# A change to a kernel

A Trainium2 kernel in raw Bass. Each change is traced through the code before it is run; then its result is given, and at the end why.

## The inputs

From the reference program:

~~~python
D_MODEL = 1024
BATCH = 1
SEQ = 256
DEPTH = 2
HEAD_DIM = 64
MIX_WIDTH = D_MODEL
MOBA_HEADS = 6
MLSTM_HEADS = 4
SWA_Q_HEADS = 6
SWA_KV_HEADS = 2
MOBA_WIDTH = MOBA_HEADS * HEAD_DIM
MLSTM_WIDTH = MLSTM_HEADS * HEAD_DIM
SWA_Q_WIDTH = SWA_Q_HEADS * HEAD_DIM
SWA_KV_WIDTH = SWA_KV_HEADS * HEAD_DIM
MOBA_BLOCK = 256
MOBA_TOPK = 3
MOBA_Q_CHUNK = 64
MLSTM_CHUNK = 64
CONV_WIDTH = 4
SWA_WINDOW = 128
ROPE_THETA = 10000.0
D_FF = 4 * D_MODEL
NORM_EPS = 1e-6
IN_SPLITS = (MOBA_WIDTH, MOBA_WIDTH, MOBA_WIDTH, SWA_Q_WIDTH, SWA_KV_WIDTH, SWA_KV_WIDTH, 2 * MLSTM_WIDTH, MLSTM_WIDTH, MLSTM_WIDTH, MLSTM_HEADS, MLSTM_HEADS)
IN_WIDTH = sum(IN_SPLITS)
GRID_W = 64
CTX_LEN = 256
N_Q_HEADS = 8
N_KV_HEADS = 2
GQA_GROUP = N_Q_HEADS // N_KV_HEADS
ATTN_WIDTH = N_Q_HEADS * HEAD_DIM
KV_WIDTH = N_KV_HEADS * HEAD_DIM
CONV_GROUPS = 4
CONV_WIDTH_2 = CONV_GROUPS * 64
CONV_K = 3
FOURIER_GROUPS = 4
FOURIER_GROUP_DIM = 64
N_BRANCHES = 3
D_FF_2 = 4 * D_MODEL
Q_BLOCK = 128
def setup_inputs(seed=0):
    out = dict(first_inputs(seed))
    for name, value in second_inputs(seed + 1).items():
        if name != "x":
            out[name + "_2"] = value
    return out
def setup_inputs(seed=0):
    import zlib
    import numpy as np
    out = dict(_drawn_inputs(seed))
    spreads = {}
    factors = {'conv_b': 4.109,
     'igate_b': 41.654,
     'mlstm_norm': 4.577,
     'moba_q_norm': 8.0,
     'moba_k_norm': 8.0,
     'swa_q_norm': 8.0,
     'swa_k_norm': 8.0,
     'swa_sinks': 3.645,
     'ctx_2': 8.0,
     'c_ctx_2': 3.045,
     'b_mod_2': 4.688,
     'g_norm1_2': 4.441,
     'g_norm2_2': 3.526,
     'g_q_2': 8.0,
     'g_k_2': 8.0}
    for name, (base, spread) in spreads.items():
        noise = np.random.default_rng([zlib.crc32(name.encode()), seed]).standard_normal(out[name].shape)
        drawn = base * np.exp(spread * noise) if base else spread * noise
        out[name] = __import__('jax').numpy.asarray(drawn.astype(out[name].dtype))
    for name, factor in factors.items():
        out[name] = (out[name] * factor).astype(out[name].dtype)
    return out
~~~

## The kernel

This version passes the check below. Parts that the changes do not touch are left out, as marked.

~~~python
from contextlib import ExitStack
from itertools import islice
import numpy as np
import concourse.bass as bass
from concourse import mybir
F32 = mybir.dt.float32
F32R = mybir.dt.float32r
ALU = mybir.AluOpType
ACT = mybir.ActivationFunctionType
AX_X = mybir.AxisListType.X
P = 128
D = 1024
KT = D // P
S = 256
NT = S // P
DEPTH = 2
DH = 64
# ... lines 18 to 34 left out
QH, KVH = 8, 2
RAW_N, HL_N = 6, 4
CW = 2048
SPLIT_LEAD = 3
N1 = 12 + 4 + 32
GR1 = 11
UC1 = 18
# ... lines 42 to 47 stand in the diff
class Slot:
    made = 0
    def __init__(self, c, groups, step=1):
        self.c, self.here, self.step, self.n = c, groups > 0, step, 2 * groups
# ... lines 52 to 69 left out
class Pass:
    def __init__(self, p):
        self.p, self.layer, self.stream = p, (0, 0, 1)[p], (1, 0, 0)[p]
# ... lines 73 to 89 left out
        self.mlp = DEPTH + p
        self.qk = p + mini
        self.att = 16 * p
# ... lines 93 to 99 stand in the diff
MT_BANK = (1, 0, 1)
PASSES = []
for _p in range(3):
# ... lines 103 to 110 left out
        self.q, self.stream = q, 1 if mini else q.stream
# ... lines 112 to 115 left out
K_ID, K_ONE, K_TRI = 0, 128, 256
# ... lines 117 to 122 left out
def shape_constants():
# ... lines 124 to 138 left out
    cols = np.tile(np.arange(64, dtype=np.float32)[:, None] * inv2, (S // 64, 1))
# ... lines 140 to 157 left out
def build(nc, a, out):
    with ExitStack() as ctx:
        at = [16512]
        def sb(name, shape, dt=F32, where=None):
            size = 4 * int(np.prod(shape[1:]))
            offset = at[0] if where is None else where
            if where is None:
                at[0] += (size + 31) // 32 * 32
            return nc.alloc_sbuf_tensor_at(name, shape, dt, offset=offset)
        def sem(name):
            return ctx.enter_context(nc.semaphore(name))
        at_raw = at[0]
        RAW = sb("RAW", [P, RAW_N, CW])
        HI = sb("HI", [P, HL_N, CW], F32R)
        LO = sb("LO", [P, RAW_N, CW], F32R, at_raw)
        X = sb("X", [P, NT, D])
        at_ah = at[0]
        AH = sb("AH", [P, KT, S], F32R)
        AL = sb("AL", [P, KT, S], F32R)
        at_yn = at[0]
# ... lines 178 to 184 left out
        PM = sb("PM", [P, 2, 512])
        at_pt = at[0]
        PTS = sb("PTS", [P, 2, 512])
        CT = sb("CT", [P, K_W])
        PAR = sb("PAR", [P, 256])
        MOD = sb("MOD", [P, DEPTH, 48, 2])
# ... lines 191 to 198 left out
        SSQ = sb("SSQ", [P, 2, NT])
# ... lines 200 to 204 left out
        NB = sb("NB", [P, MOBA_H + SWA_H, 2])
        SUM = sb("SUM", [P, MOBA_H + SWA_H, 2])
# ... lines 207 to 217 left out
        NM2 = sb("NM2", [P, QH, 2])
        SM2 = sb("SM2", [P, QH, 2])
        RN2 = sb("RN2", [P, QH, 2])
# ... lines 221 to 237 left out
        SG = sb("SG", [P, 4, S], F32, at_ptm)
        SO = sb("SO", [P, NT, ML_H * DH], F32, at_ptm)
        HIDH = sb("HIDH", [P, 2, 4, S], F32R, at_z)
        HIDL = sb("HIDL", [P, 2, 4, S], F32R, at_z + 8192)
        GA = sb("GA", [P, NT, 3 * D], F32, at_z)
        ZN = sb("ZN", [P, NT, 1024], F32, at_z + 24576)
        M2 = sb("M2", [P, NT, D], F32, at_z + 24576)
        A12 = sb("A12", [P, 2, 2, S], F32, at_yn)
        YT = sb("YT", [P, QH // 2, S], F32, at_yn + 4096)
        UB = sb("UB", [P, 3, 2, S], F32, at_pm)
        TM = sb("TM", [P, 2, 512], F32, at_pt)
        DGB = sb("DGB", [P, 8, P], F32, at_z)
        at_end = at[0]
        at[0] = at_scratch
        CTX = sb("CTX", [P, NT, D])
        QK2 = sb("QK2", [P, NT, 12, DH])
        at_qt2 = at[0]
        QT2 = sb("QT2", [P, 4, S])
        KTB = sb("KTB", [P, 2, 2 * S])
        VB = sb("VB", [P, 2 * NT, P])
        GTB = sb("GTB", [P, D], F32, at_qt2)
# ... lines 259 to 264 left out
        IDM = CT[:, K_ID:K_ID + P]
        ONES = CT[:, K_ONE:K_ONE + P]
        TRI = CT[:, K_TRI:K_TRI + P]
        PS = ctx.enter_context(nc.psum_tensor("PS", [P, 8, 512], F32))
# ... lines 269 to 274 left out
        s_used = sem("chunk_used")
        s_gfree = sem("group_evacuated")
        s_ufree = sem("ubank_evacuated")
# ... lines 278 to 344 left out
        s_qc2 = sem("qk2_transposed_copied")
# ... lines 346 to 351 left out
        s_yl = sem("branches_low")
        s_s2 = sem("scores2")
        s_n2 = sem("row_max2")
        s_x2 = sem("exp2_done")
        s_r2 = sem("exp2_sum_inverted")
        s_e2 = sem("probs2_scaled")
        s_ath = sem("attention_high")
        s_atl = sem("attention_low")
        s_t2 = sem("probs2_transposed")
        s_p2 = sem("probs2_copied")
        s_o2 = sem("head2_output")
        s_oe2 = sem("head2_output_copied")
        s_bg = sem("merge_step_done")
        s_mf = sem("merge_bank_free")
# ... lines 366 to 374 left out
        s_gt = sem("gate_rows")
# ... lines 376 to 440 left out
        def scaled_by(e):
            return norm_scale(e.q, 0, e.stream)
# ... lines 443 to 451 stand in the diff
        @block.sync
        def _(sp):
            sp.dma_start(X[:, :, :], a["x"][0].rearrange("(t p) d -> p t d", p=P)).then_inc(s_xin, 16)
            def load(c, src, kt, n):
                if c >= RAW_N:
                    sp.wait_ge(s_used, c - RAW_N + 1 + HL_N)
                if c == 1:
                    sp.wait_ge(s_cst, 16 * N_CONST)
                dst = RAW[:, c % RAW_N, 0:kt * n].rearrange("p (a n) -> p a n", a=kt)
                sp.dma_start(dst, src).then_inc(s_raw[c % RAW_N], 16)
            n_row = [0]
            def rows(dst, src):
                sp.dma_start(dst, src.partition_broadcast(P)).then_inc(s_row, 16)
# ... lines 465 to 515 left out
        def _(act):
            def cast(dst, src):
                return nc.scalar.copy(dst, src)
# ... lines 519 to 555 left out
            def sum_squares(src, free=None, m=NO_SLOT, junk=YN):
                for half in range(2):
# ... lines 558 to 561 left out
                    cols = slice(512 * half, 512 * half + 512)
                    for t in range(NT):
                        out = YN[:, t, cols] if junk is YN else junk[:, 2 * (NT * half + t):2 * (NT * half + t) + 2, :]
                        last = nc.scalar.activation(out, src[:, t, cols], ACT.Square, scale=D ** -0.5,
                                                    accum_out=SSQ[:, half, t:t + 1])
                last.then_inc(s_ss, 1)
            def high(n, scale=None, shift=None, steps=range(4)):
                for s in steps:
                    act.wait_ge(s_tp, n + s - steps[0] + 1)
                    dst = AH[:, 2 * s:2 * s + 2, :].rearrange("p a n -> p (a n)")
# ... lines 572 to 576 left out
                    for j in range(2):
                        last = nc.scalar.activation(out[:, 256 * j:256 * j + 256],
                                                    PS[:, 6 + s % 2, 256 * j:256 * j + 256], ACT.Identity,
                                                    scale=scale(2 * s + j),
# ... lines 581 to 624 left out
            for l in range(DEPTH):
                L = LAYERS[l]
                c0, g0, u0, t0, h0 = L.c_in, GR1 * l, UC1 * l, 3 * l, 12 * l
# ... lines 628 to 683 left out
                def exps(pair):
                    for h in (2 * pair, 2 * pair + 1):
                        act.wait_ge(s_nb, h0 + h + 1)
                        nc.scalar.activation(PM[:, h % 2, 0:128], PM[:, h % 2, 0:128], ACT.Exp, scale=ISC,
                                             bias=NB[:, h, 0:1], accum_out=SUM[:, h, 0:1])
                        nc.scalar.activation(PM[:, h % 2, 128:384], PM[:, h % 2, 128:384], ACT.Exp, scale=ISC,
                                             bias=NB[:, h, 1:2], accum_out=SUM[:, h, 1:2]).then_inc(s_e, 1)
# ... lines 691 to 697 left out
                def rows_kept(j):
                    act.wait_ge(s_used, L.m_o.c + 2 * j + 2 + HL_N)
                    cast(ROWS4[:, j, :], PS[:, 3, :]).then_inc(s_mrow, 1)
# ... lines 701 to 708 left out
                act.wait_ge(s_gfree, g0 + 8)
# ... lines 710 to 716 left out
                act.wait_ge(s_gfree, g0 + 9)
# ... lines 718 to 723 left out
                cast(QK[:, :, NQK + 1, :], QK[:, :, NQK - 2, :]).then_inc(s_qsw, 1)
# ... lines 725 to 737 left out
                nc.scalar.activation(SKE[:, :, :], SKE[:, :, :], ACT.Exp).then_inc(s_sko, 1)
# ... lines 739 to 747 left out
                act.wait_ge(s_used, L.c_o + 2 + 1 + HL_N)
                high(4 * t0 + 8, gain, steps=(0, 1))
                ahead(L.c_o + 3)
                act.wait_ge(s_used, L.c_o + 3 + 1 + HL_N)
# ... lines 752 to 761 stand in the diff
                    last = nc.scalar.activation(dg[:, k, :], IDM, ACT.Identity,
                                                scale=MOD[:, q.layer, M_GT[n] + k, q.stream:q.stream + 1])
                last.then_inc(s_dgb, 1)
            def gate_rows(n, banks, factor):
                act.wait_ge(s_gt, n + 1)
                for j in range(2):
                    last = nc.scalar.activation(GTB[:, 512 * j:512 * j + 512], PS[:, banks[j], :], ACT.Identity,
                                                scale=factor)
                last.then_inc(s_gtc, 1)
# ... lines 771 to 786 left out
            def tile_squares(q, t, R):
                for half in range(2):
                    act.wait_ge(s_mx, 4 * q.p + 2 * t + half + 1)
                    cols = slice(512 * half, 512 * half + 512)
                    last = nc.scalar.activation(YN[:, t, cols], R[:, t, cols], ACT.Square, scale=D ** -0.5,
                                                accum_out=SSQ[:, half, t:t + 1])
# ... lines 793 to 798 stand in the diff
                    copy_group(0, q.c - 1, ZN[:, :, N_K:1024], 256)
                    act.wait_ge(s_gfree, q.g + 2)
                    cast(VB[:, 2:4, :], ZN[:, :, N_V:1024])
# ... lines 802 to 809 left out
                if q.mini:
                    act.wait_ge(s_qk2, q.qk)
                    cast(QK2[:, :, 10, :], QK2[:, :, 9, :])
                    cast(QK2[:, :, 11, :], QK2[:, :, 8, :]).then_inc(s_qw2, 1)
                rows_out(q.m_in, q.mod_banks)
                qt0 = 3 * q.p + (1 if q.mini else 0)
                for k in range(19):
                    ahead(q.ck(k))
                    if MOD_K < k <= MOD_K + q.m_o.n and k % 2:
                        j = (k - MOD_K) // 2 - 1
                        act.wait_ge(s_used, q.m_o.at(2 * j + 1) + 1 + HL_N)
                        cast(ROWS[:, j % 2, :], PS[:, 3, :]).then_inc(s_mrow, 1)
                    if k == 18:
                        act.wait_ge(s_yc, q.p + 1)
                        act.wait_ge(s_fyc, q.p + 1)
                        act.wait_ge(s_used, q.ck(17) + 1 + HL_N)
                        cast(AH[:, 0:2, :], YC[:, :, :])
                        cast(AH[:, 2:4, :], YF[:, :, :]).then_inc(s_yh, 1)
                    if k == 0 and not q.mini:
                        act.wait_ge(s_gfree, q.g + 2)
                    if k < 3:
# ... lines 831 to 837 stand in the diff
                        copy_group(1, q.ck(k), ZN[:, :, N_Q:N_K], 512)
                    if k == 6:
                        copy_group(0, q.ck(k), ZN[:, :, N_K:1024], 256)
                        act.wait_ge(s_gfree, g0 + 3 + 2)
                        nc.scalar.activation(QK2[:, :, 0:10, :].rearrange("p t h d -> p t (h d)"), ZN[:, :, N_Q:N_V],
                                             ACT.Square).then_inc(s_sq2, 1)
                        cast(VB[:, 2 * q.stream:2 * q.stream + 2, :], ZN[:, :, N_V:1024])
                        act.wait_ge(s_fa, q.p + 1)
                        for j in range(2):
                            last = cast(A12[:, j, :, :].rearrange("p a n -> p (a n)"), PS[:, 6 + j, :])
                        last.then_inc(s_fac, 1)
# ... lines 849 to 860 stand in the diff
                        cast(QK2[:, :, 11, :], QK2[:, :, 8, :]).then_inc(s_qw2, 1)
                        for j in range(2):
# ... lines 863 to 896 stand in the diff
                ahead(q.ck(22))
                ahead(q.c_o)
# ... lines 899 to 910 left out
            for half in range(2):
                act.wait_ge(s_gfree, LP.g + GR2 - 1 + half + 2)
                cols = slice(512 * half, 512 * half + 512)
                act.dma_start(out[0].rearrange("(t p) d -> p t d", p=P)[:, :, cols], X[:, :, cols]).then_inc(s_out, 16)
            act.wait_ge(s_out, 32)
        @block.vector
        def _(dve):
# ... lines 918 to 922 left out
            tt, ts, stt = nc.vector.tensor_tensor, nc.vector.tensor_scalar, nc.vector.scalar_tensor_tensor
# ... lines 924 to 934 left out
            def norm(n, m, src):
                dve.wait_ge(s_ss, n + 1)
                stt(MS[:, 0:2], SSQ[:, 0, :], EPS, SSQ[:, 1, :], ALU.add, ALU.add).then_inc(s_ms, 1)
# ... lines 938 to 941 left out
            def low(n, scale=None, shift=None, steps=range(4)):
                for s in steps:
# ... lines 944 to 946 left out
                    dve.wait_ge(s_thi, n + s - steps[0] + 1)
# ... lines 948 to 965 left out
            def add_group(c, half, res=X, gate=None, g=None, var=None):
                dve.wait_ge(s_used, c + 1 + HL_N)
                cols = slice(512 * half, 512 * half + 512)
# ... lines 969 to 1003 left out
            def mlp(q, c, u, m, later=None):
                e = EARLY.get(q)
                for i in range(4):
                    for j in range(8):
# ... lines 1008 to 1018 left out
                        if j < 4:
                            cols = 2 * (j % 2)
# ... lines 1021 to 1041 left out
            for l in range(DEPTH):
                L = LAYERS[l]
# ... lines 1044 to 1218 left out
                tt(SKE[:, :, :], NB[:, 6:12, :], SK[:, l, :].unsqueeze(2).to_broadcast((P, 6, 2)),
                   ALU.add).then_inc(s_ske, 1)
# ... lines 1221 to 1231 left out
                for j in range(4):
                    g = L.m_o.g + j
                    tt(MOD[:, g // 12, 4 * (g % 12):4 * (g % 12) + 4, :],
                       PS[:, 3, 8 * j:8 * j + 8].rearrange("p (c s) -> p c s", s=2),
                       PAR[:, 128 + 48 * (g // 12) + 4 * (g % 12):132 + 48 * (g // 12) + 4 * (g % 12)].unsqueeze(2)
                       .to_broadcast((P, 4, 2)), ALU.add).then_inc(s_modc, 1)
# ... lines 1238 to 1251 left out
            def head_squares(q, n, h1):
# ... lines 1253 to 1256 left out
                ts(MS[:, 0:w], MS[:, 0:w], 1.0 / DH, EPS, ALU.mult, ALU.add).then_inc(s_ms, 1)
            def head_norm(q, m, h1, signal):
# ... lines 1259 to 1265 left out
                        h = QK2[:, :, a1:a2, :]
                        last = tt(h, h, GQ2[:, q.layer:q.layer + 1, i:i + 1, :].to_broadcast((P, NT, a2 - a1, DH)),
                                  ALU.mult)
# ... lines 1269 to 1282 stand in the diff
                    if n == 5:
                        last.then_inc(s_m2, 1)
                    else:
                        link(last)
            def output_step(q, t, half, R):
                if t == 0:
                    dve.wait_ge(s_bg, 10 * q.p + 8 + half + 1)
                else:
# ... lines 1291 to 1297 stand in the diff
                for b in range(2):
                    part = slice(4 * b, 4 * b + 4), slice(128 * t, 128 * t + 128)
                    dve.wait_ge(s_th, q.tile(0, t, b) + 1)
                    tt(AL[:, part[0], part[1]], PS[:, 6 + b, :].rearrange("p (a n) -> p a n", a=4),
                       AH[:, part[0], part[1]].bitcast(F32), ALU.subtract).then_inc(s_tl, 1)
            def normed_low(q, t, scale, shift):
# ... lines 1304 to 1313 left out
            def tile_norm(q, t, R):
                dve.wait_ge(s_ms2, 2 * q.p + t + 1)
                stt(MS[:, t:t + 1], SSQ[:, 0, t:t + 1], EPS, SSQ[:, 1, t:t + 1], ALU.add, ALU.add).then_inc(s_ms, 1)
                dve.wait_ge(s_rs, q.pow + 2 + t + 1)
# ... lines 1318 to 1323 stand in the diff
                    spare(q.m_in, 0)
                    head_squares(q, q.qk - 1, 8)
                    head_norm(q, q.pow, 8, True)
                    spare(q.m_in, 1)
                    low(q.t, *norm_scale(q, 0, q.stream))
# ... lines 1329 to 1331 left out
                for k in range(19):
# ... lines 1333 to 1341 left out
                    if k == 18:
                        dve.wait_ge(s_yh, q.p + 1)
                        tt(AL[:, 0:2, :], YC[:, :, :], AH[:, 0:2, :].bitcast(F32), ALU.subtract)
                        tt(AL[:, 2:4, :], YF[:, :, :], AH[:, 2:4, :].bitcast(F32), ALU.subtract).then_inc(s_yl, 1)
                    if k == 3:
                        dve.wait_ge(s_ufree, q.u + 3 + 2)
# ... lines 1348 to 1362 left out
                    if k == 8 and q.stream == 0:
                        qk = QK2[:, :, 0:10, :]
# ... lines 1365 to 1368 left out
                        tt(z[:, :, :, 0:32], qk[:, :, :, 32:64], b, ALU.mult)
                        link(tt(z[:, :, :, 32:64], qk[:, :, :, 0:32], b, ALU.mult))
                        q2 = qk.rearrange("p t h (a d) -> p t (h a) d", a=2)
# ... lines 1372 to 1411 stand in the diff
                merged_low(q, 1)
                dve.wait_ge(s_gtc, 2 * q.p + 1)
# ... lines 1414 to 1429 left out
        def _(pe):
# ... lines 1431 to 1433 left out
            nc.tensor.transpose(PS[:, 7, 0:108], PR1[0:108, :], IDM[0:108, 0:108]).then_inc(s_par, 1)
            pe.wait_ge(s_parc, 1)
            def transposes(source, n, src, steps=range(4), m=NO_SLOT, banks=(4, 5), first=0, free=0):
                if m.here:
                    for j in range(3):
                        if free and j != 1:
                            pe.wait_ge(s_gfree, free - (j == 0))
# ... lines 1441 to 1453 left out
            def residual_turned(free, n, steps):
                pe.wait_ge(s_gfree, free)
# ... lines 1456 to 1535 left out
            def half_group(c, pair, h, n=512, ts=None):
                tokens_out(c, 2 * pair, 4, n, AH[:, 4 * h:4 * h + 4, :], AL[:, 4 * h:4 * h + 4, :], h == 0, h == 1,
                           ts, 4 * h)
# ... lines 1539 to 1582 left out
            for l in range(DEPTH):
                L = LAYERS[l]
# ... lines 1585 to 1713 left out
                pe.wait_ge(s_gfree, g0 + 9)
# ... lines 1715 to 1755 left out
                half_group(L.c_o + 1, 0, 1, ts=ts)
                pe.wait_ge(s_oe, 6 * l + 6 + 1)
                pe.wait_ge(s_modc, L.m_o.g + 4)
                half_group(L.c_o + 2, 1, 0)
                residual_turned(g0 + 10, 4 * t0 + 8, (0, 1))
                half_group(L.c_o + 3, 1, 1)
# ... lines 1762 to 1768 stand in the diff
                                                       QK2[:, t, h + 2 * k:h + 2 * k + 2, :].rearrange("p h d -> p (h d)"),
                                                       IDM)
                    last.then_inc(s_qt2, 1)
            def gate_rows(n, banks):
                pe.wait_ge(s_dgb, n + 1)
                dg = DGB if n % 2 else DGA
                for j in range(2):
                    last = mm(PS[:, banks[j], :], ONES, dg[:, 4 * j:4 * j + 4, :].rearrange("p k n -> p (k n)"),
                              start=True, stop=True)
                last.then_inc(s_gt, 1)
            def merge_tile(q, t, n):
                b, half = divmod(n, 2)
                c, kt = q.ck((19, 19, 20, 20, 21, 22)[n]), 2 if b < 2 else 4
                arrived(c)
                hi, lo = slot(c, kt, D if b < 2 else 512)
                step = q.step(t, n)
                if step % 16 >= 4:
                    pe.wait_ge(s_mf, step - 4 + 1)
# ... lines 1787 to 1799 stand in the diff
                last.then_inc(s_used if t and n in (1, 3, 4, 5) else s_bg, 1)
            def output_tile(q, t, half, h):
                c = q.c_o + 2 * half + h
                arrived(c)
                hi, lo = slot(c, 4, 512)
                step = q.step(t, 6 + half)
                if h == 0:
                    pe.wait_ge(s_mf, step - 4 + 1)
                if half == 0:
# ... lines 1809 to 1815 stand in the diff
                if t:
                    last.then_inc(s_used, 1)
                elif h:
                    last.then_inc(s_bg, 1)
            def tile_transposes(q, stage, t, src):
                for b in range(2):
                    if stage or t:
                        pe.wait_ge(s_tl, q.tile(stage, t, b) - 2 + 1)
                    for j in range(4):
                        last = nc.tensor.transpose(PS[:, 6 + b, 128 * j:128 * j + 128],
                                                   src[:, t, 512 * b + 128 * j:512 * b + 128 * j + 128], IDM)
                    last.then_inc(s_tt, 1)
# ... lines 1828 to 1833 stand in the diff
                ts = q.t
                if q.mini:
                    transposes(q.src, q.t, YN, m=q.m_in, banks=q.mod_banks, free=g0 + 2)
                elif q.m_in.here:
                    for j in range(q.m_in.n):
                        pe.wait_ge(s_gfree, g0 + 1 + j // 2)
                        mod_chunk(q.m_in, j, q.mod_banks)
                for k in range(3):
                    pe.wait_ge(s_ufree, q.u + k + 1)
                    features_out(c0 + k, 4 + (q.u + k) % 2, AH, AL, None if k else ts)
                    if k == 0 and q.mini:
                        pe.wait_ge(s_qw2, q.qk)
# ... lines 1846 to 1850 left out
                pe.wait_ge(s_gfree, g0 + 1)
                tokens_out(c0 + 3, 0, KT, 256, AH, AL, True, True)
                pe.wait_ge(s_gfree, g0 + 2)
                for h in range(2):
                    half_group(c0 + 4 + h, 1, h)
                pe.wait_ge(s_gfree, g0 + 3)
                tokens_out(c0 + 6, 0, KT, 256, AH, AL, True, True)
                for f in range(2):
                    for b in range(2):
                        for t in range(NT):
                            tab = CT[:, K_CL + 2 * S * f + S * t:K_CL + 2 * S * f + S * t + S]
                            last = mm(PS[:, 6 + f, 256 * b:256 * b + 256], ZN[:, t, N_F + 128 * b:N_F + 128 * b + 128],
                                      tab, start=t == 0, stop=t == NT - 1)
# ... lines 1864 to 1871 stand in the diff
                        mod_column(j % 2, 3)
                    if k == 7:
# ... lines 1874 to 1877 left out
                                          A12[:, f, b, :], start=f == 0, stop=f == 1)
                        last.then_inc(s_fy, 1)
# ... lines 1880 to 1940 stand in the diff
                tile_transposes(q, 0, 1, M2)
                for h in range(2):
# ... lines 1943 to 1949 left out
                if q.m_mlp.here:
                    pe.wait_ge(s_mf, 16 * q.p + 13)
# ... lines 1952 to 1955 left out
                pe.wait_ge(s_mf, 16 * q.p + 16)
# ... lines 1957 to 1981 left out
~~~

## The check

Each version is built for the chip and then run in the instruction-level simulator with its race detector on. The run must end, and the outputs must be finite and agree with the reference within bounds. A version can fail by a data race, a semaphore race, a deadlock, NaN or inf, wrong values, a read of memory that it has not written, or a refusal by the build. The simulator fills memory that was never written with NaN and refuses most reads of bytes that still belong to an earlier tile.

## Change 1, to the kernel above

~~~diff
--- before.py
+++ after.py
@@ -42,6 +42,8 @@
 SRC1 = 4
 GR2 = 11
 MOD_K = 11
+MERGE_BANK = (0, 1, 3, 4)
+GATE_EVACS = (3, 3, 4, 6, 7, 8)
 UC2 = 19
 N_F, N_Q, N_K, N_V = 0, 256, 768, 896
 M_SH, M_SC, M_GT = (0, 24), (8, 32), (16, 40)
@@ -93,7 +95,7 @@
     def ck(self, k):
         return self.c_in + k + min(max(k - MOD_K, 0), self.m_o.n)
     def step(self, t, n):
-        return 16 * self.p + (6 * t + n if n < 6 else 6 + 2 * t + n)
+        return 16 * self.p + (4 * t + n if n < 4 else 4 + 2 * t + n if n < 6 else 6 + 2 * t + n)
     def tile(self, stage, t, b):
         return 8 * self.p + 4 * stage + 2 * t + b
 QT_BANK = (0, 1, 0, 0, 1, 0)
@@ -443,9 +445,8 @@
         def norm_scale(q, n, stream):
             return (lambda k: SCL[:, q.layer, n, k, stream:stream + 1],
                     lambda k: MOD[:, q.layer, M_SH[n] + k, stream:stream + 1])
-        UNITS = (0, 4, 6, 8, 10, 12, 14, 16, 20)
-        def units(k):
-            return range(*UNITS[k - 11:k - 9]) if k >= 11 else ()
+        def pair_of(k):
+            return 2 * (k - 11)
         def head_tile(v):
             return 2 * (v // 4) + v % 2, v % 4 // 2
         block = ctx.enter_context(nc.Block())
@@ -752,10 +753,10 @@
                 high(4 * t0 + 10, gain, steps=(2, 3))
                 sum_squares(X, junk=QKT)
                 mlp(l, L.c_mlp, u0 + 2)
-            def keys_out(qk, j, ctx):
+            def keys_out(qk, j, ctx, bank):
                 act.wait_ge(s_qt2, j + 1)
                 cast(KTB[:, :, S * ctx:S * ctx + S],
-                     PS[:, 6, :].rearrange("p (a n) -> p a n", a=2)).then_inc(s_qc2, 1)
+                     PS[:, bank, :].rearrange("p (a n) -> p a n", a=2)).then_inc(s_qc2, 1)
             def gate_diagonals(q, n, dg):
                 act.wait_ge(s_modc, 12 * q.layer + 6 * n + 6)
                 for k in range(8):
@@ -793,6 +794,24 @@
                 last.then_inc(s_ms2, 1)
             for q in PASSES:
                 c0, g0, R = q.c_in, q.g, CTX if q.stream else X
+                n = 256 if q.stream else 512
+                def pair(v0):
+                    for v in (v0, v0 + 1):
+                        h, t = head_tile(v)
+                        act.wait_ge(s_n2, q.att + v + 1)
+                        act.wait_ge(s_t2, q.att + v + 1)
+                        nc.scalar.activation(PM[:, v % 2, 0:n], PS[:, 4 + v % 2, 0:n], ACT.Exp,
+                                             bias=NM2[:, h, t:t + 1], accum_out=SM2[:, h, t:t + 1]).then_inc(s_x2, 1)
+                    for v in (v0, v0 + 1):
+                        h, t = head_tile(v)
+                        act.wait_ge(s_r2, q.att + v + 1)
+                        nc.scalar.activation(PM[:, v % 2, 0:n], PM[:, v % 2, 0:n], ACT.Identity,
+                                             scale=RN2[:, h, t:t + 1]).then_inc(s_e2, 1)
+                    if v0 >= 4 and v0 % 4 == 2:
+                        heads_out2((v0 - 4) // 4)
+                def heads_out2(m):
+                    act.wait_ge(s_o2, 8 * q.p + 2 * m + 2 + 1)
+                    cast(YT[:, m, :], PS[:, 2, 0:S]).then_inc(s_oe2, 1)
                 if q.mini:
                     ahead(q.c - 1)
                     sum_squares(X, q.g - 1 + 2)
@@ -831,7 +850,7 @@
                         act.wait_ge(s_used, q.ck(k) + 1 + HL_N)
                         cast(UB[:, k, :, :].rearrange("p a n -> p (a n)"), PS[:, 4 + (q.u + k) % 2, :]).then_inc(s_ufree, 1)
                     if k == 0 and q.mini:
-                        keys_out(q.qk - 1, 3 * (q.qk - 1), 1)
+                        keys_out(q.qk - 1, 3 * (q.qk - 1), 1, 6)
                     if k == 3:
                         copy_group(0, q.ck(k), ZN[:, :, N_F:N_Q], 256)
                     if k == 5:
@@ -849,12 +868,6 @@
                     if k == 7:
                         act.wait_ge(s_fy, q.p + 1)
                         cast(YF[:, :, :].rearrange("p a n -> p (a n)"), PS[:, 6, :]).then_inc(s_fyc, 1)
-                    if k >= 8 and k % 2 == 0:
-                        j = k // 2 - 4
-                        act.wait_ge(s_used, q.ck(k) + 1 + HL_N)
-                        for t in range(NT):
-                            last = nc.scalar.activation(GA[:, t, 512 * j:512 * j + 512], PS[:, t, :], ACT.Tanh, scale=0.5)
-                        last.then_inc(s_gfree, 1)
                     if k == 10:
                         act.wait_ge(s_qk2, q.qk + 1)
                         cast(QK2[:, :, 10, :], QK2[:, :, 9, :])
@@ -863,34 +876,24 @@
                             act.wait_ge(s_qt2, qt0 + j + 1)
                             cast(QT2[:, 2 * j:2 * j + 2, :].rearrange("p a n -> p (a n)"),
                                  PS[:, 6 + j, :]).then_inc(s_qc2, 1)
-                        keys_out(q.qk, qt0 + 2, q.stream)
-                    n = 256 if q.stream else 512
-                    for v0 in units(k)[::2]:
-                        for v in (v0, v0 + 1):
-                            if v < 16:
-                                h, t = head_tile(v)
-                                act.wait_ge(s_n2, q.att + v + 1)
-                                act.wait_ge(s_t2, q.att + v + 1)
-                                nc.scalar.activation(PM[:, v % 2, 0:n], PS[:, 4 + v % 2, 0:n], ACT.Exp,
-                                                     bias=NM2[:, h, t:t + 1],
-                                                     accum_out=SM2[:, h, t:t + 1]).then_inc(s_x2, 1)
-                        for v in (v0, v0 + 1):
-                            if v < 16:
-                                h, t = head_tile(v)
-                                act.wait_ge(s_r2, q.att + v + 1)
-                                nc.scalar.activation(PM[:, v % 2, 0:n], PM[:, v % 2, 0:n], ACT.Identity,
-                                                     scale=RN2[:, h, t:t + 1]).then_inc(s_e2, 1)
-                        if v0 >= 4 and v0 % 4 == 2:
-                            m = (v0 - 4) // 4
-                            act.wait_ge(s_o2, 8 * q.p + 2 * m + 2 + 1)
-                            cast(YT[:, m, :], PS[:, 2, 0:S]).then_inc(s_oe2, 1)
+                        keys_out(q.qk, qt0 + 2, q.stream, 5)
+                    if k >= 8 and k % 2 == 0:
+                        j = k // 2 - 4
+                        act.wait_ge(s_used, q.ck(k) + 1 + HL_N)
+                        for t in range(NT):
+                            last = nc.scalar.activation(GA[:, t, 512 * j:512 * j + 512],
+                                                        PS[:, t + (2 if k == 10 else 0), :], ACT.Tanh, scale=0.5)
+                        last.then_inc(s_gfree, 1)
+                    if k >= 11:
+                        pair(pair_of(k))
                     if MOD_K <= k < MOD_K + q.m_o.n:
                         ahead(q.m_o.at(k - MOD_K))
                 ahead(q.ck(19))
+                heads_out2(3)
                 act.wait_ge(s_oe2, 4 * q.p + 4 + 1)
                 cast(AH[:, 4:8, :], YT[:, :, :]).then_inc(s_ath, 1)
                 gate_diagonals(q, 0, DGA)
-                gate_rows(2 * q.p, (4, 5), 0.5)
+                gate_rows(2 * q.p, (2, 5), 0.5)
                 ahead(q.ck(20))
                 merged_high(q, 0)
                 ahead(q.ck(21))
@@ -1269,14 +1272,14 @@
                 last.then_inc(s_qk2, 1) if signal else link(last)
             def merge_step(q, t, n):
                 b, half = divmod(n, 2)
-                if t == 0 or n < 1 or n == 2:
-                    dve.wait_ge(s_bg, 10 * q.p + (n if t == 0 else 6 + n // 2) + 1)
+                if t == 0 or n in (0, 2):
+                    dve.wait_ge(s_bg, 10 * q.p + ((n if n < 4 else n + 2) if t == 0 else 4 + n // 2) + 1)
                 else:
                     dve.wait_ge(s_used, q.ck((19, 19, 20, 20, 21, 22)[n]) + 1 + HL_N)
                 cols = slice(512 * half, 512 * half + 512)
                 ga = GA[:, t, D * b + 512 * half:D * b + 512 * half + 512]
                 dst = M2[:, t, cols] if b == 0 else TM[:, n % 2, :]
-                stt(dst, ga, 1.0, PS[:, q.step(t, n) % 4, :], ALU.add, ALU.mult).then_inc(s_mf, 1)
+                stt(dst, ga, 1.0, PS[:, MERGE_BANK[q.step(t, n) % 4], :], ALU.add, ALU.mult).then_inc(s_mf, 1)
                 if b:
                     dve.wait_ge(s_mf, q.step(t, n) + 1)
                     last = tt(M2[:, t, cols], M2[:, t, cols], TM[:, n % 2, :], ALU.add)
@@ -1291,7 +1294,7 @@
                     dve.wait_ge(s_used, q.c_o + 2 * half + 1 + 1 + HL_N)
                 cols = slice(512 * half, 512 * half + 512)
                 n = q.step(t, 6 + half)
-                tt(TM[:, half, :], PS[:, n % 4, :], GTB[:, cols], ALU.mult).then_inc(s_mf, 1)
+                tt(TM[:, half, :], PS[:, MERGE_BANK[n % 4], :], GTB[:, cols], ALU.mult).then_inc(s_mf, 1)
                 dve.wait_ge(s_mf, n + 1)
                 tt(R[:, t, cols], TM[:, half, :], R[:, t, cols], ALU.add).then_inc(s_mx, 1)
             def merged_low(q, t):
@@ -1318,6 +1321,23 @@
                 ts(YN[:, t, :], R[:, t, :], RS[:, t:t + 1], None, ALU.mult).then_inc(s_nt, 1)
             for q in PASSES:
                 c0, g0, R = q.c_in, q.g, CTX if q.stream else X
+                n = 256 if q.stream else 512
+                def pair(v0):
+                    for v in (v0, v0 + 1):
+                        h, t = head_tile(v)
+                        dve.wait_ge(s_s2, q.att + v + 1)
+                        nc.vector.tensor_reduce(NM2[:, h, t:t + 1], PS[:, 4 + v % 2, 0:n], AX_X, ALU.max,
+                                                negate=True).then_inc(s_n2, 1)
+                    for v in (v0, v0 + 1):
+                        h, t = head_tile(v)
+                        dve.wait_ge(s_x2, q.att + v + 1 + 2)
+                        nc.vector.reciprocal(RN2[:, h, t:t + 1], SM2[:, h, t:t + 1]).then_inc(s_r2, 1)
+                        if v >= 2:
+                            turned_out(v - 2)
+                def turned_out(v):
+                    dve.wait_ge(s_t2, q.att + v + 1 + 2)
+                    dve.wait_ge(s_o2, 8 * q.p + v // 2 + 1)
+                    nc.vector.tensor_copy(PTS[:, v % 2, 0:n], PS[:, 6 + v % 2, 0:n]).then_inc(s_p2, 1)
                 if q.mini:
                     ahead(q.c - 1)
                     norm(q.norm, q.pow - 1, R)
@@ -1372,40 +1392,26 @@
                         link(tt(q2, q2, cos.to_broadcast((P, NT, 20, 32)), ALU.mult))
                         tt(qk[:, :, :, 0:32], qk[:, :, :, 0:32], z[:, :, :, 0:32], ALU.subtract)
                         tt(qk[:, :, :, 32:64], qk[:, :, :, 32:64], z[:, :, :, 32:64], ALU.add).then_inc(s_qk2, 1)
-                    n = 256 if q.stream else 512
-                    for v0 in units(k)[::2]:
-                        for v in (v0, v0 + 1):
-                            if v < 16:
-                                h, t = head_tile(v)
-                                dve.wait_ge(s_s2, q.att + v + 1)
-                                nc.vector.tensor_reduce(NM2[:, h, t:t + 1], PS[:, 4 + v % 2, 0:n], AX_X, ALU.max,
-                                                        negate=True).then_inc(s_n2, 1)
-                        for v in (v0, v0 + 1):
-                            if v < 16:
-                                h, t = head_tile(v)
-                                dve.wait_ge(s_x2, q.att + v + 1 + 2)
-                                nc.vector.reciprocal(RN2[:, h, t:t + 1], SM2[:, h, t:t + 1]).then_inc(s_r2, 1)
-                            if 2 <= v < 18:
-                                dve.wait_ge(s_t2, q.att + v - 2 + 1 + 2)
-                                dve.wait_ge(s_o2, 8 * q.p + (v - 2) // 2 + 1)
-                                nc.vector.tensor_copy(PTS[:, v % 2, 0:n], PS[:, 6 + v % 2, 0:n]).then_inc(s_p2, 1)
+                    if k >= 11:
+                        pair(pair_of(k))
                     if MOD_K <= k < MOD_K + q.m_o.n:
                         ahead(q.m_o.at(k - MOD_K))
                 ahead(q.ck(19))
-                merge_step(q, 0, 0)
-                merge_step(q, 0, 1)
+                for v in (14, 15):
+                    turned_out(v)
+                for m in range(4):
+                    merge_step(q, 0, m)
+                merge_step(q, 1, 0)
                 dve.wait_ge(s_ath, q.p + 1)
                 tt(AL[:, 4:8, :], YT[:, :, :], AH[:, 4:8, :].bitcast(F32), ALU.subtract).then_inc(s_atl, 1)
-                for n in range(2, 6):
-                    merge_step(q, 0, n)
-                merge_step(q, 1, 0)
-                merge_step(q, 1, 1)
+                for m in range(1, 4):
+                    merge_step(q, 1, m)
                 ahead(q.ck(20))
-                merge_step(q, 1, 2)
-                merge_step(q, 1, 3)
-                merged_low(q, 0)
+                merge_step(q, 0, 4)
+                merge_step(q, 0, 5)
                 ahead(q.ck(21))
                 merge_step(q, 1, 4)
+                merged_low(q, 0)
                 merge_step(q, 1, 5)
                 ahead(q.ck(22))
                 ahead(q.c_o)
@@ -1762,7 +1768,7 @@
                 mlp(l, L.c_mlp, u0 + 2, NO_SLOT, 4 * t0 + 8, g0 + 11)
             def turn_heads(n, steps):
                 for j, (h, bank) in enumerate(steps):
-                    pe.wait_ge(s_qc2, n + j + (2 if len(steps) == 1 or j == 2 else 1))
+                    pe.wait_ge(s_qc2, n + (2 if len(steps) == 1 else j + 1 if j < 2 else 2))
                     for k in range(2):
                         for t in range(NT):
                             last = nc.tensor.transpose(PS[:, bank, 256 * k + 128 * t:256 * k + 128 * t + 128],
@@ -1787,13 +1793,11 @@
                 elif step % 16 == 0:
                     pe.wait_ge(s_gfree, q.g + 9 + 2)
                 elif step % 16 == 2:
-                    pe.wait_ge(s_oe2, 4 * q.p + 4 + 1)
-                elif step % 16 == 3:
                     pe.wait_ge(s_modc, q.m_o.g + q.m_o.groups)
                 cols = slice(512 * half, 512 * half + 512) if b < 2 else slice(0, 512)
                 for j in range(kt):
                     th, tl = (w[:, 2 * b + j, 128 * t:128 * t + 128] for w in (AH, AL))
-                    o = PS[:, step % 4, :]
+                    o = PS[:, MERGE_BANK[step % 4], :]
                     mm(o, th, hi[:, j, cols], start=j == 0, stop=False)
                     mm(o, th, lo[:, j, cols], start=False, stop=False)
                     last = mm(o, tl, hi[:, j, cols], start=False, stop=j == kt - 1)
@@ -1809,7 +1813,7 @@
                     pe.wait_ge(s_tl, q.tile(0, t, h) + 1)
                 for j in range(4):
                     th, tl = (w[:, 4 * h + j, 128 * t:128 * t + 128] for w in (AH, AL))
-                    o = PS[:, step % 4, :]
+                    o = PS[:, MERGE_BANK[step % 4], :]
                     mm(o, th, hi[:, j, :], start=h == 0 and j == 0, stop=False)
                     mm(o, th, lo[:, j, :], start=False, stop=False)
                     last = mm(o, tl, hi[:, j, :], start=False, stop=h == 1 and j == 3)
@@ -1828,6 +1832,34 @@
             for q in PASSES:
                 c0, g0 = q.c_in, q.g
                 qt0 = 3 * q.p + (1 if q.mini else 0)
+                n = 256 if q.stream else 512
+                def scores2(v0):
+                    for v in (v0, v0 + 1):
+                        pe.wait_ge(s_x2, q.att + v + 1)
+                    for v in (v0, v0 + 1):
+                        h, t = head_tile(v)
+                        r = 64 * (h % 2)
+                        mm(PS[:, 4 + v % 2, 0:n], QT2[r:r + 64, h // 2, 128 * t:128 * t + 128],
+                           KTB[r:r + 64, 0 if h // 4 == h % 2 else 1, 2 * S - n if q.stream else 0:2 * S],
+                           start=True, stop=True).then_inc(s_s2, 1)
+                def turn2(v0):
+                    for v in (v0, v0 + 1):
+                        pe.wait_ge(s_e2, q.att + v + 1)
+                        pe.wait_ge(s_p2, q.att + v + 1)
+                        for j in range(n // 128):
+                            last = nc.tensor.transpose(PS[:, 6 + v % 2, 128 * j:128 * j + 128],
+                                                       PM[:, v % 2, 128 * j:128 * j + 128], IDM)
+                        last.then_inc(s_t2, 1)
+                def values2(v0):
+                    m, t = divmod(v0 // 2, 2)
+                    pe.wait_ge(s_p2, q.att + v0 + 2 + 2)
+                    pe.wait_ge(s_oe2, 4 * q.p + m + 1)
+                    for j in range(n // 128):
+                        for e in range(2):
+                            last = mm(PS[DH * e:DH * e + DH, 2, 128 * t:128 * t + 128],
+                                      VB[:, j + 2 * q.stream, DH * (m // 2):DH * (m // 2) + DH],
+                                      PTS[:, e, 128 * j:128 * j + 128], start=j == 0, stop=j == n // 128 - 1)
+                    last.then_inc(s_o2, 1)
                 if q.mini:
                     pe.wait_ge(s_gfree, g0 - 1 + 1)
                     tokens_out(q.c - 1, 0, KT, 256, AH, AL, True, True, q.t - 4)
@@ -1864,8 +1896,8 @@
                 last.then_inc(s_fa, 1)
                 for k in range(7, 19):
                     if k % 2:
-                        pe.wait_ge(s_gfree, g0 + 3 + (k - 7) // 2 + 2)
-                    half_group(q.ck(k), 0, (k - 7) % 2)
+                        pe.wait_ge(s_gfree, g0 + GATE_EVACS[(k - 7) // 2] + 2)
+                    half_group(q.ck(k), 1 if k in (9, 10) else 0, (k - 7) % 2)
                     if MOD_K < k <= MOD_K + q.m_o.n and k % 2:
                         j = (k - MOD_K) // 2 - 1
                         pe.wait_ge(s_mrow, q.m_o.g + j + 1)
@@ -1880,61 +1912,43 @@
                     if k == 10:
                         pe.wait_ge(s_qw2, q.qk + 1)
                         pe.wait_ge(s_fyc, q.p + 1)
-                        turn_heads(qt0, ((0, 6), (4, 7), (8, 6)))
+                        pe.wait_ge(s_ufree, q.u + 3 + 2)
+                        turn_heads(qt0, ((0, 6), (4, 7), (8, 5)))
+                    if k == 11:
                         pe.wait_ge(s_qc2, qt0 + 3 + 2)
-                    n = 256 if q.stream else 512
-                    for v0 in units(k)[::2]:
-                        if v0 == 18:
-                            pe.wait_ge(s_yl, q.p + 1)
-                            merge_tile(q, 0, 0)
-                            merge_tile(q, 0, 1)
-                        for v in (v0, v0 + 1):
-                            if v < 16:
-                                pe.wait_ge(s_x2, q.att + v + 1)
-                        for v in (v0, v0 + 1):
-                            if v < 16:
-                                h, t = head_tile(v)
-                                r = 64 * (h % 2)
-                                mm(PS[:, 4 + v % 2, 0:n], QT2[r:r + 64, h // 2, 128 * t:128 * t + 128],
-                                   KTB[r:r + 64, 0 if h // 4 == h % 2 else 1, 2 * S - n if q.stream else 0:2 * S],
-                                   start=True, stop=True).then_inc(s_s2, 1)
-                        for v in (v0, v0 + 1):
-                            if 2 <= v < 18:
-                                pe.wait_ge(s_e2, q.att + v - 2 + 1)
-                                pe.wait_ge(s_p2, q.att + v - 2 + 1)
-                                for j in range(n // 128):
-                                    last = nc.tensor.transpose(PS[:, 6 + v % 2, 128 * j:128 * j + 128],
-                                                               PM[:, v % 2, 128 * j:128 * j + 128], IDM)
-                                last.then_inc(s_t2, 1)
+                    if k >= 11:
+                        v0 = pair_of(k)
+                        scores2(v0)
+                        if v0 >= 2:
+                            turn2(v0 - 2)
                         if v0 >= 4:
-                            m, t = divmod((v0 - 4) // 2, 2)
-                            pe.wait_ge(s_p2, q.att + v0 - 4 + 2 + 2)
-                            pe.wait_ge(s_oe2, 4 * q.p + m + 1)
-                            for j in range(n // 128):
-                                for e in range(2):
-                                    last = mm(PS[DH * e:DH * e + DH, 2, 128 * t:128 * t + 128],
-                                              VB[:, j + 2 * q.stream, DH * (m // 2):DH * (m // 2) + DH],
-                                              PTS[:, e, 128 * j:128 * j + 128], start=j == 0, stop=j == n // 128 - 1)
-                            last.then_inc(s_o2, 1)
+                            values2(v0 - 4)
                     if MOD_K <= k < MOD_K + q.m_o.n:
                         j = k - MOD_K
                         if j == 0:
-                            pe.wait_ge(s_gfree, g0 + 2 + 2)
+                            pe.wait_ge(s_gfree, g0 + 5 + 2)
                         elif j % 2 == 0:
                             pe.wait_ge(s_modc, q.m_o.g + j // 2)
                         mod_chunk(q.m_o, j, (3, 3, 3))
-                for n in (2, 3):
-                    merge_tile(q, 0, n)
+                pe.wait_ge(s_yl, q.p + 1)
+                merge_tile(q, 0, 0)
+                merge_tile(q, 0, 1)
+                turn2(14)
+                values2(12)
+                merge_tile(q, 0, 2)
+                merge_tile(q, 0, 3)
+                values2(14)
+                for m in range(4):
+                    merge_tile(q, 1, m)
+                pe.wait_ge(s_oe2, 4 * q.p + 4 + 1)
+                gate_rows(2 * q.p, (2, 5))
                 pe.wait_ge(s_atl, q.p + 1)
-                for n in range(4, 6):
-                    merge_tile(q, 0, n)
-                gate_rows(2 * q.p, (4, 5))
-                for n in range(4):
-                    merge_tile(q, 1, n)
+                for m in (4, 5):
+                    merge_tile(q, 0, m)
+                merge_tile(q, 1, 4)
                 pe.wait_ge(s_m2, 2 * q.p + 1)
                 tile_transposes(q, 0, 0, M2)
-                for n in range(4, 6):
-                    merge_tile(q, 1, n)
+                merge_tile(q, 1, 5)
                 for h in range(2):
                     output_tile(q, 0, 0, h)
                 pe.wait_ge(s_m2, 2 * q.p + 2)
~~~

### Trace

1. Hunks in order.
   - New constants `MERGE_BANK = (0, 1, 3, 4)` and `GATE_EVACS`.
   - `step` is renumbered for the merge order.
   - `units` becomes `pair_of`.
   - `keys_out` takes a bank.
   - ACT gets `pair` and `heads_out2`. The gate evacuation moves after the k == 10 block and reads banks 2 and 3 at k = 10. `heads_out2(3)` follows the loop, and gate rows use banks (2, 5).
   - DVE `merge_step` gets new `s_bg` counts and banks, and `output_step` new banks.
   - DVE gets `pair` and `turned_out`. The merge order changes and four merges move ahead of the `s_ath` wait.
   - `turn_heads` waits differently. `merge_tile` loses its `s_oe2` wait, and `s_modc` moves to step 2.
   - PE gets `scores2`, `turn2` and `values2`, a new tail order, and group k = 9, 10 on banks 2 and 3.

2. Step numbers. Merges (0,0) to (0,3) give 0 to 3 and (1,0) to (1,3) give 4 to 7. (0,4) and (0,5) give 8 and 9, (1,4) and (1,5) give 10 and 11, and outputs give 12 to 15. PE issues them in exactly that order. Each waits `s_mf` at `step - 4 + 1`, so the earlier user of the same `MERGE_BANK` entry has been read.

3. `s_bg` counts. PE increments it for (0,0), (0,1), (0,2), (0,3), (1,0), (1,2), (0,4), (0,5), then the two outputs: values 1 to 10 above 10p. DVE waits n + 1 for the first four, `4 + n // 2` + 1 = 5 and 6 for (1,0) and (1,2), `n + 2` + 1 = 7 and 8, and outputs 9 and 10. All agree.

4. Gate banks. `s_gfree` value g0 + m + 2 means m groups are done: k = 3, 5, 6, then the gates. k = 9 waits for 3 done, and banks 2 and 3 were last used by k = 4, 5, evacuated second. k = 11 waits for 4, which is the gate of k = 8 on banks 0 and 1. k = 13 waits for 6, the gate of k = 12. The modulation chunk on bank 3 at k = 11 waits `g0 + 5 + 2`, which is the k = 10 gate read from banks 2 and 3. `values2` first writes bank 2 at k = 13, after the wait for 6. These hold.

5. Keys on bank 5. The transpose waits `s_ufree` at `q.u + 3 + 2`, which is all three feature groups evacuated. `scores2(0)` writes banks 4 and 5 only after `pe.wait_ge(s_qc2, qt0 + 3 + 2)` at k = 11, so `keys_out` has read bank 5.

6. Could the attention pipeline deadlock?
   - At k = 11 PE does scores 0 and 1. At k = 12 it does scores 2 and 3 (`s_x2` of 0 and 1), then turns 0 and 1 on `s_e2`. At k = 13 it does scores 4 and 5, turns 2 and 3, and `values2(0)`.
   - DVE `pair(2)` waits for exp 2, which waits for `s_t2` of turn 0, issued at k = 12. It then copies 0 and 1, which `values2(0)` needs.
   - At k = 14 ACT's `heads_out2(0)` needs units 0 and 1. Unit 1 is `values2(2)` at PE k = 14, fed by DVE at k = 13.
   - At k = 18 PE does scores 14, turn 12 and values 10, and ACT's `heads_out2(2)` needs exactly values 8 and 10.
   - No cycle appears in the printed lines.

7. The tail after the loop. PE issues: merges (0,0) and (0,1); `turn2(14)`; `values2(12)`; merges (0,2) and (0,3); `values2(14)`; then the merges of t = 1. `turned_out(14)` waits `s_t2` of turn 14 and `s_o2` at 8p + 8, which is seven units, the last being `values2(12)`. All of that is issued earlier, so `values2(14)` gets its `s_p2`. Bank 4 for merge (0,3) follows `turn2(14)`, which waited `s_e2` of 14, after exp 14 had read bank 4. Banks 2 and 5 for the gate rows follow `s_oe2` at 4p + 5 and `s_e2` of 15. The PSUM side closes.

8. What about the SBUF buffers of the merges that moved ahead of the `s_ath` wait? `merge_step` writes `M2` for b = 0 and `TM[:, n % 2, :]` for b = 1. The allocation reads `at_pt = at[0]`, then `PTS = sb("PTS", [P, 2, 512])`, then `TM = sb("TM", [P, 2, 512], F32, at_pt)`. TM and PTS are therefore the same 4096 bytes per partition, and `TM[:, 0, :]` is `PTS[:, 0, :]`.

9. Who still reads PTS when DVE reaches merge (0,2)? `values2(14)` takes `PTS[:, e, 128 * j:128 * j + 128]` for e = 0 and 1 as its moving operand. DVE runs `turned_out(14)` and `turned_out(15)`, which fill PTS slots 0 and 1, and then `merge_step(q, 0, m)` for m = 0 to 3.
   - At m = 2 the only cross-engine wait is `dve.wait_ge(s_bg, 10 * q.p + 3)`. PE's merge (0,2) gives that increment and is issued before `values2(14)`.
   - The `stt(dst, ga, 1.0, PS[...])` then writes all 512 columns of `TM[:, 0, :]`.
   - At m = 3 it waits `s_bg` 10p + 4, from merge (0,3), also before `values2(14)`, and writes `TM[:, 1, :]`.

10. Is there any other edge from `values2(14)` to those writes? Its increment is `s_o2`, number 8p + 9 with the initial one. The last DVE wait on `s_o2` is 8p + 8 in `turned_out(15)`, satisfied by `values2(12)`. ACT waits for 8p + 9 in `heads_out2(3)`, then raises `s_oe2` and `s_ath`, but DVE waits `s_ath` only after merge (0,3) and merge (1,0). In the removed order, merges n = 2 to 5 came after `dve.wait_ge(s_ath, q.p + 1)`, and that wait kept TM off PTS. The Trainium skill's architecture page says engines run in parallel and order themselves only through semaphores, so program order on PE holds back nothing on DVE.

11. Times in pass 0. After merge (0,2) finishes, PE still has merge (0,3) to stream before `values2(14)`, while DVE may already store into slot 0. With n = 256 in the context pass, columns 0 to 255 of PTS slot 0 are both overwritten and read. In later passes all 512 columns are. The overlap is certain in every pass; nothing depends on a left-out line.

12. Remaining places. The second gate rows and the lines after `s_mf` 16p + 13 are left out, so whether they touch bank 4 before step 15 is read cannot be told. `heads_out2(3)` precedes the `s_oe2` wait, and `gate_diagonals` follows as before.

13. Weighing: bank, count and pipeline changes close on printed lines. The aliased TM/PTS write by DVE merges (0,2) and (0,3) against PE's `values2(14)` has no ordering. Wrong values would follow from the same overlap, but the race detector should meet the unordered accesses first, in the first pass. The forecast is a data race.

Verdict before the run: it fails with a data race (chance of passing: 3 in 100).

### Result

The version failed with a data race.

~~~text
RaceCondition: Single-core race (core 0)
WRITE(TM_119) without proper synchronization with prior op WRITE(PTS_60) which is DVE instruction #639, but this WRITE is only synchronized with DVE instructions through #637.
Prior Instruction I-4272 : DVE TensorCopy wait:S[head2_output]>=8 out=[dt.float32@PTS_60_set:[[1024, 128], [1, 256]]] in=[dt.float32@PS_set+3072:[[4096, 128], [1, 256]]]  update:S[probs2_copied]++1
Current Instruction I-4281 : DVE TensorScalarPtr wait:S[merge_step_done]>=3 out=[dt.float32@TM_119_set:[[1024, 128], [1, 512]]] in=[dt.float32@GA_113_set+1024:[[6144, 128], [1, 512]], 1, dt.float32@PS_set+1536:[[4096, 128], [1, 512]]] op0=AluOpType.add reverse0=False op1=AluOpType.mult reverse1=False apply_transpose=False is_tensor_scalar_addr=False is_scalar_tensor_tensor=True is_tensor_tensor_scan=False negate_second_output=False  update:S[merge_bank_free]++1
~~~

## Trying a fix

Steps 8 to 10 found it. I-4272 is `turned_out(14)`, bank 6 (3072) into PTS; I-4281 is merge (0,2), bank 3 (1536), `s_bg` 3. The message pairs writes #639 and TM; waiting `s_o2` at 8p + 9 covers both copies, through `s_p2`, and `values2(14)`'s reads.

~~~diff
--- before.py
+++ after.py
@@ -1401,4 +1401,6 @@
                     turned_out(v)
                 for m in range(4):
+                    if m == 2:
+                        dve.wait_ge(s_o2, 8 * q.p + 8 + 1)
                     merge_step(q, 0, m)
                 merge_step(q, 1, 0)
~~~

The wait is met by `values2(14)`, which itself waited for `s_p2` at 16p + 18, so both PTS copies and their reads precede the TM writes. PE reaches it through merges (0,2) and (0,3), steps 2 and 3, which need no `s_mf`, so no cycle forms. The merge order stays. The remaining risk is a second fault hidden behind the first, likely bank 4 against the left-out gate-row or modulation lines of the tail. Chance of passing: 71 in 100.

The patched version passed the check.

The run confirms that the wait closes the reported race and that no further fault shows in the check; it was not run on a chip. It cures the fault: both TM slots are written after their PTS copies and reads. It gives up the overlap of DVE's merges (0,2) and (0,3) with `values2(14)`. The forecast's doubt over bank 4 was a guess at left-out lines. The try's claim that no cycle forms also leaned on lines not printed: merge (0,2) waits for `s_modc` and for its chunk through `arrived(c)`, and the lines that feed these waits are largely left out. That these waits are met is shown by the run, which ended.

## Why change 1 failed

In the check, issue order on DVE does not order two writes to the same bytes: DVE has to see its earlier copy finished through a wait or an explicit drain, and another engine's reads of those bytes through a semaphore.

Before the change, `dve.wait_ge(s_ath, q.p + 1)` gave both, since `s_ath` is reached through `values2(14)` and ACT's last `s_oe2`.

Whether the write pair harms a chip is not settled. The reads by `values2(14)` are unordered with the same store; the Trainium skill's architecture page calls unsynchronised access a real hazard, so a chip could read wrong probabilities.

The trace in hindsight. Steps 8 to 10 decided it. The pair that they followed was `values2(14)` against `TM`; the check met DVE's own copy against the merge first, a same-engine write pair that the trace did not consider. Both pairs come from the same lines.

Step 2 is false at "Each waits `s_mf`": `if step % 16 >= 4` exempts steps 0 to 3. Step 1 is false at "four merges move ahead of the `s_ath` wait": merges (0,0) and (0,1) already stood ahead of it, so three move, namely (0,2), (0,3) and (1,0). Step 11 is too strong at "The overlap is certain": what is certain is that no order exists, while its timing was not shown.

The `s_bg`, `s_o2`, `s_gfree` and pipeline counts recount correctly. The patched version leaves them untouched, and its pass supports steps 3 to 7 in the simulator. It also closes step 12's doubt over the left-out second gate rows, for the check only.

To carry over. When steps move ahead of a wait, list every buffer they write and every allocation that shares bytes with it. Then check that a wait or an explicit drain still orders them after the earlier readers and writers of those bytes, on DVE the same engine's writes included.
